# A change to a kernel

A Trainium2 kernel in Tile for eight cores. Each change is traced through the code before it is run; then its result is given, and at the end why.

## The inputs

From the reference program:

~~~python
D_MODEL = 2048
BATCH = 1
SEQ = 256
DEPTH = 1
HEAD_DIM = 128
N_HEADS_DSA = 8
N_HEADS_MOBA = 8
KV_LATENT = 256
IDX_HEADS = 16
IDX_DIM = 64
DSA_TOPK_MAX = 256
MOBA_BLOCK = 256
MOBA_TOPK_MAX = 3
N_MEM = 256
N_HEADS_MEM = 4
D_FF = -(-8 * D_MODEL // (3 * 256)) * 256
ATTN_Q_BLOCK = 128
MOBA_Q_BLOCK = 64
DSA_WIDTH = N_HEADS_DSA * HEAD_DIM
MOBA_WIDTH = N_HEADS_MOBA * HEAD_DIM
MEM_WIDTH = N_HEADS_MEM * HEAD_DIM
SPLIT_SIZES = (DSA_WIDTH, KV_LATENT, IDX_HEADS * IDX_DIM, IDX_DIM, IDX_HEADS,
               MOBA_WIDTH, MOBA_WIDTH, MOBA_WIDTH, D_MODEL, D_MODEL)
IN_WIDTH = sum(SPLIT_SIZES)
ALPHA = (2.0 * DEPTH) ** 0.25
BETA = (8.0 * DEPTH) ** -0.25
LN_EPS = 1e-5
kernel_name = 'hybrid_dsa_moba_gated_deepnorm'
_drawn_inputs = setup_float32
def setup_float32(seed: int = 0) -> dict:
    key = jax.random.key(0)
    ks = jax.random.split(key, 20)
    f32 = jnp.float32
    def nrm(k, shape, scale):
        return jax.random.normal(k, shape, f32) * scale
    v_off = sum(SPLIT_SIZES[:7])
    col_scale = jnp.ones((IN_WIDTH,), f32).at[v_off:v_off + MOBA_WIDTH].set(BETA)
    kv_scale = jnp.ones((2 * MEM_WIDTH,), f32).at[MEM_WIDTH:].set(BETA)
    return {
        'x': nrm(ks[0], (BATCH, SEQ, D_MODEL), 1.0),
        'mem': nrm(ks[1], (BATCH, N_MEM, D_MODEL), 1.0),
        'w_in': nrm(ks[2], (DEPTH, D_MODEL, IN_WIDTH), D_MODEL ** -0.5) * col_scale,
        'b_gate': nrm(ks[3], (DEPTH, 2, D_MODEL), 0.02),
        'kv_norm_g': 1.0 + nrm(ks[4], (DEPTH, KV_LATENT), 0.02),
        'idx_k_norm_g': 1.0 + nrm(ks[5], (DEPTH, IDX_DIM), 0.02),
        'idx_k_norm_b': nrm(ks[6], (DEPTH, IDX_DIM), 0.02),
        'w_uk': nrm(ks[7], (DEPTH, N_HEADS_DSA, HEAD_DIM, KV_LATENT), HEAD_DIM ** -0.5),
        'w_uv': nrm(ks[8], (DEPTH, N_HEADS_DSA, KV_LATENT, HEAD_DIM), BETA * KV_LATENT ** -0.5),
        'w_o_dsa': nrm(ks[9], (DEPTH, DSA_WIDTH, D_MODEL), BETA * DSA_WIDTH ** -0.5),
        'w_o_moba': nrm(ks[10], (DEPTH, MOBA_WIDTH, D_MODEL), BETA * MOBA_WIDTH ** -0.5),
        'w_out': nrm(ks[11], (DEPTH, D_MODEL, D_MODEL), BETA * D_MODEL ** -0.5),
        'w_q_mem': nrm(ks[12], (DEPTH, D_MODEL, MEM_WIDTH), D_MODEL ** -0.5),
        'w_kv_mem': nrm(ks[13], (DEPTH, D_MODEL, 2 * MEM_WIDTH), D_MODEL ** -0.5) * kv_scale,
        'w_o_mem': nrm(ks[14], (DEPTH, MEM_WIDTH, D_MODEL), BETA * MEM_WIDTH ** -0.5),
        'w_ffn_in': nrm(ks[15], (DEPTH, D_MODEL, 2 * D_FF), BETA * D_MODEL ** -0.5),
        'w_ffn_out': nrm(ks[16], (DEPTH, D_FF, D_MODEL), BETA * D_FF ** -0.5),
        'ln_g': 1.0 + nrm(ks[17], (DEPTH, 3, D_MODEL), 0.02),
        'ln_b': nrm(ks[18], (DEPTH, 3, D_MODEL), 0.02),
    }
def setup_float32(seed=0):
    import zlib
    import numpy as np
    out = dict(_drawn_inputs(seed))
    spreads = {}
    factors = {'b_gate': 8.0, 'kv_norm_g': 8.0, 'idx_k_norm_g': 8.0, 'idx_k_norm_b': 8.0}
    for name, (base, spread) in spreads.items():
        noise = np.random.default_rng([zlib.crc32(name.encode()), seed]).standard_normal(out[name].shape)
        drawn = base * np.exp(spread * noise) if base else spread * noise
        out[name] = __import__('jax').numpy.asarray(drawn.astype(out[name].dtype))
    for name, factor in factors.items():
        out[name] = (out[name] * factor).astype(out[name].dtype)
    return out
def setup_inputs():
    return {k: jnp.asarray(v).astype(jnp.bfloat16) for k, v in setup_float32(0).items()}
~~~

## The kernel

This version passes the check below. Parts that the changes do not touch are left out, as marked.

~~~python
import contextlib
import numpy as np
import ml_dtypes
from concourse import mybir
import concourse.bass as bass
BF = mybir.dt.bfloat16
F32 = mybir.dt.float32
ALU = mybir.AluOpType
ACT = mybir.ActivationFunctionType
AX = mybir.AxisListType
G8 = [list(range(8))]
ALPHA = 2.0 ** 0.25
EPS = 1e-5
NEG = -1e30
TAKEN = -3e38
SCALE = 128.0 ** -0.5
def input_shard_spec():
    return {}
def _consts():
# ... lines 20 to 27 left out
    p = np.arange(128)
    for i in range(8):
        selq[i, p % 8 == i] = 1.0
    perm = np.zeros((128, 128), np.float32)
    perm[p, 8 * (p % 16) + p // 16] = 1.0
    cb = np.concatenate([eye, np.ones((128, 32), np.float32), dm[0], dm[1], selq, perm], 1)
    selr = np.zeros((128, 8, 128), np.float32)
    for c in range(8):
        for q in range(16):
            selr[q::16, c, 8 * q + c] = 1.0
# ... lines 38 to 44 stand in the diff
    pc[:, :, 5] = -0.5
    causal = np.zeros((8, 32, 256), np.float32)
    for c in range(8):
        j = c % 4
        pc[c, :, 0] = 2.0 ** -(2 * j + 1)
        pc[c, :, 1] = 2.0 ** -(2 * j + 2)
        pc[c, :, 2] = 1.0 if c >= 4 else 0.0
        pc[c, :, 3] = 0.0 if c >= 4 else 1.0
        for i in range(32):
            tt = 128 * (i // 16) + 16 * c + i % 16
            causal[c, i, tt + 1:] = NEG
    return (cb.astype(ml_dtypes.bfloat16), selr.reshape(128, 1024).astype(ml_dtypes.bfloat16),
            cf, pc, causal)
def kernel(tc, ins, outs):
    nc = tc.nc
    V, A, P, S, T = nc.vector, nc.scalar, nc.gpsimd, nc.sync, nc.tensor
    pid = nc.partition_id()
    isd = pid // 4
    half = pid % 2
    cb_np, selr_np, cf_np, pc_np, ca_np = _consts()
    t_cb = nc.inline_tensor(cb_np, name="t_cb")
    t_selr = nc.inline_tensor(selr_np, name="t_selr")
    t_cf = nc.inline_tensor(cf_np, name="t_cf")
    t_pc = nc.inline_tensor(pc_np, name="t_pc")
    t_ca = nc.inline_tensor(ca_np, name="t_ca")
    x = ins["x"][0]
    w_in = ins["w_in"][0].rearrange("(k p) c -> p k c", p=128)
    kview = lambda ap: ap.rearrange("(k p) c -> p k c", p=128)
    own2 = lambda ap: ap.rearrange("(r k p) c -> r p k c", p=128, k=2)[bass.ds(pid, 1)].rearrange("a p k c -> (a p) k c")
    def load(eng, out, in_, after=None):
        d = eng.dma_start(out, in_)
        for a in ([] if after is None else after if isinstance(after, list) else [after]):
            tc.add_manual_dep(d.ins, a.ins.name,
                              mybir.DependencyInfo(mybir.DependencyClass.Sync, mybir.DependencyReason.DATA),
                              reason="order of loads and exchanges")
        return d
    with contextlib.ExitStack() as stack:
        sb = stack.enter_context(tc.sbuf_pool(name="sb", bufs=1))
        wk = stack.enter_context(tc.sbuf_pool(name="wk", bufs=2))
# ... lines 84 to 87 left out
        def ps(name, dt=F32):
            return pp.tile([128, 512 if dt == F32 else 1024], dt, tag="ps", name=name)
        def rsqrt(out, in_, scale):
            n = out.shape[0]
            A.activation(out, in_, ACT.Ln, bias=eps[0:n], scale=scale)
            return A.activation(out, out, ACT.Exp, scale=-0.5)
        def exchange(name, o, i, **kw):
            with tc.collective(replica_groups=G8, shared_outs=[o], sems=1, stream=name) as cc:
                inc = cc.remote_dma_broadcast_einops(o, i, remote_sem=cc.sems[0], **kw)
                cc.wait_inc(cc.sems[0], inc, acquire=[o])
        stack.enter_context(tc.manual_schedule(engines={mybir.EngineType.PE, mybir.EngineType.DVE, mybir.EngineType.SP, mybir.EngineType.Activation}))
        wz = sb.tile([128, 512], BF, name="wz")
        V.memset(wz[:], 0.0)
        wps = pwarm.tile([128, 512], F32, name="wps")
        def warm(n):
            for _ in range(n):
                T.matmul(wps[:], wz[:, 0:128], wz[:], start=True, stop=True)
        A.preload_act_table_set("natural_log_exp_and_others")
        onef = sb.tile([8, 128], F32, name="onef")
        V.memset(onef[:], 1.0 / 2048)
# ... lines 108 to 111 left out
        wb = [ea.tile([128, 16, 256], BF, name=f"wb{i}") for i in range(3)]
        wga = ea.tile([128, 16, 512], BF, name="wga")
        idt = sb.tile([128, 160], BF, name="idt")
        A.dma_start(idt[:], t_cb[:, 0:160])
# ... lines 116 to 118 left out
            (A if i % 2 else S).dma_start(xn[:, :, 512 * i:512 * i + 512], xv[:, :, 512 * i:512 * i + 512])
        pc = sb.tile([128, 6], F32, name="pc")
        eps = pc[:, 4:5]
        A.dma_start(pc[:], t_pc[bass.ds(pid, 1)].rearrange("a p c -> (a p) c"))
        prk = ea.tile([2, 128], BF, name="prk")
        for j in range(2):
            A.dma_start(prk[0:1, 64 * j:64 * j + 64], ins["idx_k_norm_g"][:, :])
        jj = pid % 4
        off1 = S.snap(jj * 256 + 3408 - isd * 2128)
        off2 = S.snap(jj * 256 + 2384 - isd * 2384)
# ... lines 129 to 140 stand in the diff
        P.dma_start(prm[0:32, :], ins["ln_g"][0, 0:2].rearrange("a (r c) -> (a r) c", c=128))
        P.dma_start(prm[32:64, :], ins["ln_b"][0, 0:2].rearrange("a (r c) -> (a r) c", c=128))
        P.dma_start(prm[64:96, :], ins["b_gate"][0].rearrange("a (r c) -> (a r) c", c=128))
        P.dma_start(prm[96:98, :], ins["kv_norm_g"][0].rearrange("(r c) -> r c", c=128))
        ca = ea.tile([32, 256], F32, name="ca")
        P.dma_start(ca[:], t_ca[bass.ds(pid, 1)].rearrange("a p c -> (a p) c"))
        idb = idt[:, 0:128]
        oneb = idt[:, 128:129]
        idf = cfa[:, 0:32]
        selhw = cfa[:, 32:64]
        warm(6)
        xT = ea.tile([128, 16, 256], BF, name="xT")
        for g in range(4):
            px = ps(f"px{g}", BF)
            for kk in range(4):
                for t in range(2):
                    T.transpose(px[:, 256 * kk + 128 * t:256 * kk + 128 * t + 128],
                                xn[:, t, 512 * g + 128 * kk:512 * g + 128 * kk + 128], idb)
            for hf, cp in ((0, V.tensor_copy), (1, A.copy)):
# ... lines 160 to 162 left out
        for k in range(16):
            for c in range(2):
                T.matmul(pb1[c][:, 0:256], wb[0][:, k, 128 * c:128 * c + 128], xT[:, k, :], start=k == 0, stop=k == 15)
        xoT = ea.tile([128, 16, 32], BF, name="xoT")
        V.tensor_copy(xoT[:].rearrange("p k (b q) -> p k b q", b=2),
                      xT[:].rearrange("p k (b s q) -> p k b s q", b=2, s=8)[:, :, :, bass.ds(pid, 1), :].rearrange("p k b s q -> p k b (s q)"))
        qcp = []
        for c in range(2):
            for ho in range(2):
# ... lines 172 to 174 left out
                qcp.append((V.tensor_copy if c == 0 else A.copy)(dst, src))
        qr = sb.tile([128, 8, 128], F32, name="qr", tag="qr")
        exchange("qx", qr[:], qs[:].rearrange("p s a c t -> p s (a c t)"), rearrange="R p S f -> S p R f")
        qT = ea.tile([128, 2, 256], BF, name="qT")
        pb2 = [ps(f"pb2{c}") for c in range(2)]
        def block2(c, k0, k1):
            for k in range(k0, k1):
                T.matmul(pb2[c][:, 0:256], wb[1][:, k, 128 * c:128 * c + 128], xT[:, k, :], start=k == 0, stop=k == 15)
            if k1 == 16:
                A.mul(qT[:, c, :], pb2[c][:, 0:256], SCALE)
        pt = ps("pt", BF)
# ... lines 186 to 193 stand in the diff
        st6 = ea.tile([32, 6], F32, name="st6")
        mv = ea.tile([32, 2], F32, name="mv")
        rs = ea.tile([32, 1], F32, name="rs")
        V.bn_stats(st6[:], pkw[0:32, 0:64])
        V.bn_aggr(mv[:], st6[:])
        rsqrt(rs[:], mv[:, 1:2], 1.0)
        kn2 = ea.tile([32, 2, 64], F32, name="kn2")
# ... lines 201 to 207 stand in the diff
        kcp = V.tensor_scalar(ksnd[:], pkT[:, 0:32], kgc[:, 0:1], kgc[:, 1:2], ALU.mult, ALU.add)
        kall = sb.tile([128, 256], F32, name="kall")
        exchange("kx", kall[:], ksnd[:], repeat="R p (b q) -> S p (b R q)", sizes=dict(b=2))
        pcol = sb.tile([128, 98], F32, name="pcol")
        V.tensor_copy(pcol[:], pt[:, 0:98])
        wsc = ea.tile([128, 4], F32, name="wsc")
        for ho in range(2):
            for hh in range(2):
                b0 = 64 * ho + 32 * hh
# ... lines 217 to 224 stand in the diff
        S.dma_start(wuk[:], ins["w_uk"][0, bass.ds(hoff, 2)].rearrange("h p c -> p h c"))
        wuv = ea.tile([128, 2, 2, 128], BF, name="wuv")
        for h in range(2):
            S.dma_start(wuv[:, :, h, :], ins["w_uv"][0, bass.ds(hoff + h, 1)].rearrange("a (k p) d -> p (a k) d", p=128))
        cb = ea.tile([128, 512], BF, name="cb")
        S.dma_start(cb[:], t_cb[:, 160:672])
        dm = [cb[:, 0:256], cb[:, 256:512]]
        c256 = S.snap(pid * 256)
        for g in range(2):
# ... lines 234 to 239 stand in the diff
        hb = sb.tile([128, 4], F32, name="hb")
        V.tensor_scalar(hb[:], own[:, 8:12], -1.0, None, ALU.mult)
        own_gb1 = sb.tile([128, 2, 2], BF, name="own_gb1")
        V.tensor_copy(own_gb1[:, :, 0], own[:, 0:2])
        V.tensor_copy(own_gb1[:, :, 1], own[:, 4:6])
        ab = sb.tile([128, 8], F32, name="ab")
        V.tensor_scalar(ab[:, 4:6], own[:, 0:2], ALPHA, None, ALU.mult)
        V.tensor_scalar(ab[:, 6:8], own[:, 4:6], ALPHA, None, ALU.mult)
        V.tensor_tensor(ab[:, 0:2], ab[:, 4:6], own[:, 2:4], ALU.mult)
        V.tensor_tensor(ab[:, 2:4], ab[:, 6:8], own[:, 2:4], ALU.mult)
        sI = sb.tile([128, 3, 128], BF, name="sI")
# ... lines 251 to 257 stand in the diff
            T.matmul(p_[:, 0:256], qr[:, 4 + j, :], kall[:], start=True, stop=True)
            rl = wk.tile([128, 256], F32, name="rl", tag="wa")
            A.activation(rl[:], p_[:, 0:256], ACT.Relu)
            if j == 0:
# ... lines 262 to 272 stand in the diff
            m8 = wk.tile([32, 8], F32, name="m8")
            V.max(m8[:], sc[:])
            V.match_replace(sc[:], m8[:], sc[:], TAKEN)
        msn = ea.tile([32, 256], BF, name="msn")
        mlast = V.tensor_scalar(msn[:], sc[:], -2e38, NEG, ALU.is_gt, ALU.mult)
        msk = sb.tile([128, 2, 256], BF, name="msk")
        exchange("mx", msk[:], msn[:], repeat="R (b p) f -> S (R p) b f", sizes=dict(b=2))
        wo = [sb.tile([128, 8, 256], BF, name=f"wo{i}") for i in range(2)]
        load(S, wo[0][:], kview(ins["w_o_moba"][0])[:, :, bass.ds(c256, 256)], after=mlast)
        S.dma_start(wo[1][:], kview(ins["w_o_dsa"][0])[:, :, bass.ds(c256, 256)])
        wout = sb.tile([128, 16, 256], BF, name="wout")
        for h in range(2):
            S.dma_start(wout[:, 8 * h:8 * h + 8, :], kview(ins["w_out"][0])[:, 8 * h:8 * h + 8, bass.ds(c256, 256)])
        w1b = sb.tile([128, 16, 896], BF, name="w1b")
        wf = kview(ins["w_ffn_in"][0])
        wfo = ins["w_ffn_out"][0]
        f0 = S.snap(pid * 704)
        def load_w1b(u, h, after=None):
            k = slice(4 * h, 4 * h + 4)
            load(S, w1b[:, k, 448 * u:448 * u + 448], wf[:, k, bass.ds(f0 + 5632 * u + 256, 448)], after=after)
# ... lines 293 to 297 left out
        for t in range(2):
            p_ = ps(f"pb3{t}")
            for k in range(16):
                T.matmul(p_[:, 0:256], xT[:, k, 128 * t:128 * t + 128], wb[2][:, k, :], start=k == 0, stop=k == 15)
            junk = wk.tile([128, 256], F32, name="junk", tag="wa")
            A.activation(junk[:], p_[:, 0:256], ACT.Square, accum_out=ssq[:, t:t + 1])
            rsqrt(rsc[:, t:t + 1], ssq[:, t:t + 1], 1.0 / 256)
            A.mul(rsc[:, t:t + 1], rsc[:, t:t + 1], pc[:, 2:3])
            A.mul(cn[:, t, :], p_[:, 0:256], rsc[:, t:t + 1])
            A.mul(vm[:, t, :], p_[:, 0:256], pc[:, 3:4])
        gt = sb.tile([128, 2, 2, 256], F32, name="gt")
        pgt = {}
        def gate(g, c, k0, k1):
            if k0 == 0:
                pgt[g, c] = ps(f"pgt{g}{c}")
            p_ = pgt[g, c]
            for k in range(k0, k1):
                T.matmul(p_[:, 0:256], wga[:, k, 256 * g + 128 * c:256 * g + 128 * c + 128], xT[:, k, :], start=k == 0, stop=k == 15)
            if k1 == 16:
                A.activation(gt[:, g, c, :], p_[:, 0:256], ACT.Exp, bias=hb[:, 2 * g + c:2 * g + c + 1], scale=-1.0)
        pw = ps("pw", BF)
        for h in range(2):
            for c in range(2):
                T.transpose(pw[:, 256 * h + 128 * c:256 * h + 128 * c + 128], wuk[:, h, 128 * c:128 * c + 128], idb)
        wukT = ea.tile([128, 2, 2, 128], BF, name="wukT")
        A.copy(wukT[:].rearrange("p h c d -> p (h c d)"), pw[:, 0:512])
        gate(0, 0, 0, 10)
        pcT = ps("pcT", BF)
        for t in range(2):
            for c in range(2):
                T.transpose(pcT[:, 256 * c + 128 * t:256 * c + 128 * t + 128], cn[:, t, 128 * c:128 * c + 128], idb)
        for c in range(2):
            A.mul(cnT[:, c, :], pcT[:, 256 * c:256 * c + 256], pcol[:, 96 + c:97 + c])
# ... lines 331 to 333 left out
        for h in range(2):
            p_ = ps(f"pk{h}")
            for c in range(2):
                T.matmul(p_[:, 0:256], wukT[:, h, c, :], cnT[:, c, :], start=c == 0, stop=False)
            T.matmul(p_[:, 0:256], idb, kTm[:, h, :], start=False, stop=True)
            A.copy(kT[:, h, :], p_[:, 0:256])
# ... lines 340 to 358 left out
        def soft_max(h):
            for t in range(2):
# ... lines 361 to 363 left out
                V.tensor_reduce(nm[:, i:i + 1], d, AX.X, ALU.max, negate=True)
                A.activation(pr[h][:, 128 * t:128 * t + n], d, ACT.Exp, bias=nm[:, i:i + 1], accum_out=sm[:, i:i + 1])
        def soft_n(h, t):
            i = 2 * h + t
            d = pr[h][:, 128 * t:128 * t + 128 * (t + 1)]
            V.reciprocal(sm[:, i:i + 1], sm[:, i:i + 1])
            V.tensor_scalar(d, d, sm[:, i:i + 1], None, ALU.mult)
        def soft_t(h):
            pT = ps(f"pT{h}", BF)
            for i in range(3):
                T.transpose(pT[:, 128 * i:128 * i + 128], pr[h][:, 128 * i:128 * i + 128], idb)
            V.tensor_copy(prT[h][:], pT[:, 0:384])
        def att(h):
# ... lines 377 to 379 left out
            o = A.copy(oT[:, h, :], o_[:, 0:256])
            exchange(f"ox{h}", oa[h][:], oT[:, h, :], repeat="R p f -> S p R f")
            return o
        def gate_fin(g):
            V.tensor_scalar(gt[:, g], gt[:, g], 1e38, 1.0, ALU.min, ALU.add)
            A.activation(gt[:, g], gt[:, g], ACT.Ln)
            A.activation(gt[:, g], gt[:, g], ACT.Exp, scale=-1.0)
        ksd = sb.tile([128, 8, 512], BF, name="ksd", tag="snd")
        krv = sb.tile([128, 8, 512], BF, name="krv", tag="rcv")
        ksv = ksd[:].rearrange("p (h j) f -> p h j f", j=2)
        kvl = [None]
        def mem_k(h):
            p_ = ps(f"pmk{h}")
            for c in range(2):
                T.matmul(p_[:, 0:256], wkv[:, c, 128 * h:128 * h + 128], mT[:, c, :], start=c == 0, stop=c == 1)
            A.copy(ksv[:, h, 0, 0:256], p_[:, 0:256])
            P.tensor_copy(ksv[:, h, 1, 0:256], ksv[:, h, 0, 0:256])
        def mem_v(t):
            p_ = ps(f"pmv{t}")
            for c in range(2):
                T.matmul(p_[:], mT[:, c, 128 * t:128 * t + 128], wkv[:, c, 512:1024], start=c == 0, stop=c == 1)
            for j, cp in ((0, A.copy), (1, V.tensor_copy)):
                kvl[0] = cp(ksv[:, :, j, 256 + 128 * t:384 + 128 * t], p_[:].rearrange("p (h d) -> p h d", h=4))
        soft_max(0)
        soft_max(1)
        for t in range(2):
            p_ = ps(f"pv{t}")
            for c in range(2):
                T.matmul(p_[:, 0:256], cnT[:, c, 128 * t:128 * t + 128], wuv[:, c, :, :].rearrange("p h d -> p (h d)"), start=c == 0, stop=False)
            T.matmul(p_[:, 0:256], idb, vm[:, t, :], start=False, stop=True)
            A.copy(vv[:, t, :], p_[:, 0:256])
        gate(0, 1, 4, 14)
        soft_n(0, 0)
        soft_n(0, 1)
        soft_t(0)
        gate(0, 1, 14, 16)
        gate(1, 0, 0, 6)
        soft_n(1, 0)
        soft_n(1, 1)
        att(0)
# ... lines 420 to 429 stand in the diff
        xw = sb.tile([128, 2, 256], F32, name="xw")
        P.tensor_scalar(xw[:], xT[:, bass.ds(pid * 2, 2), :], ALPHA, None, ALU.mult)
        xwg = sb.tile([128, 2, 256], F32, name="xwg")
        for c in range(2):
            P.tensor_scalar(xwg[:, c, :], xw[:, c, :], own[:, c:c + 1], None, ALU.mult)
        early.close()
        la = stack.enter_context(tc.sbuf_pool(name="la", bufs=1, reuse_waits="tile"))
        w2 = la.tile([128, 6, 2048], BF, name="w2")
        w1a = la.tile([128, 16, 512], BF, name="w1a")
# ... lines 439 to 445 stand in the diff
        for h in range(2):
            if h == 1:
                pm = ps("pm", BF)
                for c in range(2):
                    for t in range(2):
                        T.transpose(pm[:, 256 * c + 128 * t:256 * c + 128 * t + 128], mo[:, t, 128 * c:128 * c + 128], idb)
                mT = sb.tile([128, 2, 256], BF, name="mT")
                A.copy(mT[:].rearrange("p c t -> p (c t)"), pm[:, 0:512])
            for c in range(2):
# ... lines 455 to 457 left out
        for c in range(2):
            t1 = wk.tile([128, 256], F32, name="mt1", tag="wa")
            t2 = wk.tile([128, 256], F32, name="mt2", tag="wb")
            V.tensor_tensor(t1[:], pab[c][0][:, 0:256], gt[:, 1, c, :], ALU.mult)
            V.tensor_tensor(t2[:], pab[c][1][:, 0:256], gt[:, 0, c, :], ALU.mult)
            mgl = V.tensor_tensor(mg[:, c, :], t1[:], t2[:], ALU.add)
            exchange(f"mg{c}", ma[c][:], mg[:, c, :], repeat="R p f -> S p R f")
        wq = sb.tile([128, 2, 512], BF, name="wq")
        load(S, wq[:], own2(ins["w_q_mem"][0]), after=mgl)
        for h in range(4):
            mem_k(h)
        for t in range(2):
            mem_v(t)
# ... lines 471 to 477 stand in the diff
        for j in range(2):
            V.tensor_copy(z1g[:, :, j, 128:130], own_gb1[:])
        py = [ps(f"py{c}") for c in range(2)]
        for hf in range(2):
            for c in range(2):
                for r in range(8):
# ... lines 484 to 495 stand in the diff
                T.matmul(p2[:], onef[:], sa[:], start=True, stop=True)
            else:
                for i in range(2):
                    T.matmul(p2[:], oneh[:], sa[:, i, :], start=i == 0, stop=i == 1)
            return p2
        def stat_full(name, p2):
            mu = sb.tile([128, 256], F32, name="mu" + name)
            rst = sb.tile([128, 256], F32, name="rst" + name)
            muc = A.mul(mu[:], p2[:, 0:256], -1.0)
            A.square(rst[:], p2[:, 0:256])
            V.tensor_tensor(rst[:], p2[:, 256:512], rst[:], ALU.subtract)
            rsqrt(rst[:], rst[:], 1.0)
            return mu, rst, muc
        qlast = [None, None]
        qsd = la.tile([128, 8, 130], BF, name="qsd")
        pq = [ps(f"pq{h}") for h in range(4)]
        psta = ps("psta")
        for c in range(2):
            jt = lambda a: a.rearrange("p (j t) -> p j t", j=2)
            V.tensor_tensor(z1[:, c, :], xw[:, c, :], py[c][:, 0:256], ALU.add)
            V.scalar_tensor_tensor(z1g[:, c, :, 0:128], jt(py[c][:, 0:256]), own[:, c:c + 1], jt(xwg[:, c, :]), ALU.mult, ALU.add)
            A.copy(zb[:, c, 0, :], z1[:, c, :])
            A.square(zb[:, c, 1, :], z1[:, c, :])
# ... lines 519 to 559 stand in the diff
        smm = sb.tile([128, 1], F32, name="smm_")
# ... lines 561 to 585 stand in the diff
            T.matmul(om_[:, 0:128], kvm[:, 256 + 128 * i:384 + 128 * i], pmT[:, 128 * i:128 * i + 128], start=i == 0, stop=i == 1)
        om = sb.tile([128, 128], BF, name="om_s")
# ... lines 588 to 594 stand in the diff
        za = [sb.tile([128, 8, 258], BF, name=f"za{c}", tag=f"big{c}") for c in range(2)]
        for c in range(2):
            P.tensor_copy(za[c][:, :, 256:258].rearrange("p r g -> p g r"),
                          pcol[:, 0:64].rearrange("p (g l r c) -> p l c g r", g=2, l=2, c=2)[:, 1, c])
        warm(5)
        pwm = [ps(f"pwm{c}") for c in range(2)]
        for c in range(2):
            for h in range(4):
                T.matmul(pwm[c][:, 0:256], wom[:, h, 128 * c:128 * c + 128], oma[:, 2 * h:2 * h + 2, :].rearrange("p j t -> p (j t)"), start=h == 0, stop=h == 3)
        pstb = ps("pstb")
        for c in range(2):
            V.scalar_tensor_tensor(z2g[:, c, :], pwm[c][:, 0:256], own[:, 2 + c:3 + c], x1g[:, c, :], ALU.mult, ALU.add)
# ... lines 607 to 644 stand in the diff
        def fev(p_):
            bw = wk.tile([128, 2], F32, name="bw")
            A.copy(bw[:], p_[:, 256:258])
            t1 = wk.tile([128, 256], F32, name="ft1", tag="wa")
            V.scalar_tensor_tensor(t1[:], mu2[:], bw[:, 0:1], p_[:, 0:256], ALU.mult, ALU.add)
            V.tensor_tensor(t1[:], t1[:], rst2[:], ALU.mult)
            return t1, bw
        def wcol(m, u):
            if m < 2:
                return lambda k: w1a[:, k, 256 * u + 128 * m:256 * u + 128 * m + 128]
            return lambda k: w1b[:, k, 448 * u + 128 * (m - 2):448 * u + 128 * (m - 2) + 128]
        def fout(m, pg_, pu_):
            tg, bg = fev(pg_)
            sg = wk.tile([128, 256], F32, name="sg", tag="wb")
            A.activation(sg[:], tg[:], ACT.Silu, bias=bg[:, 1:2])
# ... lines 660 to 666 stand in the diff
        mu2, rst2, _ = stat_full("b", stat_bcast("b", sa2))
        fout(0, pg0, pu0)
        def ftile(m):
            pp2 = []
            for u in range(2):
                p_ = ps(f"pf{'gu'[u]}{m}")
                for hf in range(2):
                    fmm(p_, wcol(m, u), hf)
                pp2.append(p_)
            fout(m, *pp2)
        ftile(1)
        x2t = la.tile([128, 2, 256], F32, name="x2t", tag="x1")
        x2s = la.tile([128, 2, 256], BF, name="x2s")
        for c in range(2):
            P.tensor_tensor(x2t[:, c, :], z2[:, c, :], mu2[:], ALU.add)
            P.tensor_tensor(x2t[:, c, :], x2t[:, c, :], rst2[:], ALU.mult)
            P.tensor_scalar(x2t[:, c, :], x2t[:, c, :], own[:, 2 + c:3 + c], own[:, 6 + c:7 + c], ALU.mult, ALU.add)
            P.tensor_scalar(x2s[:, c, :], x2t[:, c, :], ALPHA, None, ALU.mult)
# ... lines 685 to 689 left out
        for b in range(2):
            for c in range(2):
                T.transpose(px2[:, 256 * b + 128 * c:256 * b + 128 * c + 128], x2s[:, c, 128 * b:128 * b + 128], idb)
        x2k = la.tile([128, 512], BF, name="x2k")
        A.copy(x2k[:], px2[:, 0:512])
        x2r = sb.tile([128, 512], BF, name="x2r")
        exchange("x2", x2r[:], x2k[:], rearrange="R (S q) f -> S (R q) f")
# ... lines 697 to 700 left out
        sg = wk.tile([128, 256], F32, name="sgt", tag="wb")
        A.activation(sg[64:128, :], tt[0:64, :], ACT.Silu, bias=bt[0:64, 1:2])
        V.scalar_tensor_tensor(hT[64:128, 5, :], tt[64:128, :], bt[64:128, 1:2], sg[64:128, :], ALU.add, ALU.mult)
        g3 = la.tile([128, 2, 256], BF, name="g3")
        p_ = ps("pg3")
        T.matmul(p_[:], cq[:], g3r[:].rearrange("p a f -> p (a f)"), start=True, stop=True)
        A.copy(g3[:].rearrange("p a f -> p (a f)"), p_[:])
# ... lines 708 to 714 left out
        z3 = [None, None]
        fsl = [None]
        def fo_mm(b, e0, e1, last_apart=False, hook=None):
            pf = {e: ps(f"pf{b}{e}") for e in range(e0, e1)}
            for part in ((0, 5), (5, 6)) if last_apart else ((0, 6),):
                for e in range(e0, e1):
                    for i in range(*part):
                        if hook is not None and i == 3:
                            hook()
                        T.matmul(pf[e][:, 0:256], hT[:, korder[i], 128 * b:128 * b + 128], w2[:, korder[i], 256 * e:256 * e + 256], start=i == 0, stop=i == 5)
            for e in range(e0, e1):
                fsl[0] = (A.copy if e % 2 == 0 else V.tensor_copy)(fs[:, b, 256 * e:256 * e + 256], pf[e][:, 0:256])
        def fo_x(b, e0, e1):
            f = slice(256 * e0, 256 * e1)
            exchange(f"fx{b}{e0}", frt[:, b, f], fs[:, b, f], rearrange="R (S q) f -> S (R q) f")
        def z_mm(b, e0, e1):
            if z3[b] is None:
                z3[b] = ps(f"z3{b}")
                T.matmul(z3[b][:, 0:256], perm[:], x2r[:, 256 * b:256 * b + 256], start=True, stop=False)
            for e in range(e0, e1):
# ... lines 735 to 752 stand in the diff
            V.scalar_tensor_tensor(yb[:], y3[:], r3[:, 0:1], g3[:, 1, :], ALU.mult, ALU.add)
            return yb
        def store(b, yb):
            with tc.collective(replica_groups=G8, shared_outs=[yo[b][:]], sems=2, stream=f"yx{b}") as cc:
                for i in range(2):
                    r = slice(64 * i, 64 * i + 64)
                    cc.remote_dma_broadcast_einops(yo[b][r], yb[r], remote_sem=cc.sems[i], repeat="R p f -> S p R f")
                for i in range(2):
                    cc.wait_inc(cc.sems[i], 16, acquire=[yo[b][64 * i:64 * i + 64]])
# ... lines 762 to 782 left out
        for o, i in pend:
            load(S, o, i, after=fsl[0])
# ... lines 785 to 788 left out
~~~

## The check

Each version is built for the chip and then run in the instruction-level simulator with its race detector on. The run must end, and the outputs must be finite and agree with the reference within bounds. A version can fail by a data race, a semaphore race, a deadlock, NaN or inf, wrong values, a read of memory that it has not written, or a refusal by the build. The simulator fills memory that was never written with NaN and refuses most reads of bytes that still belong to an earlier tile. Tile gives a tile its slot at its first write; tiles of one tag take their slots in the order in which the code first writes them, while other ready work may be reordered; a deadlock over slots is found when the kernel is built. The race detector takes semaphore waits and drains, with what follows from them, as order. Queue order serves between TensorE's matmuls and transposes, except in the row-tile case below; on another engine it does not order a compute instruction's write after an earlier compute instruction's read, whatever the distance. It also counts as data races, when nothing orders them, two engines on one PSUM bank and 32-partition quadrant, reads included; two matmuls from different row tiles of one tiling mode into one bank and quadrant; and two Pool instructions in which different Q7 cores both read or both write the same 16 partitions, the cores being counted from each operand's start partition. A wait on an engine's compute instruction covers its earlier compute instructions. Most reads of SBUF or PSUM bytes last written under another tensor's name are refused, padding included.

## Change 1, to the kernel above

~~~diff
--- before.py
+++ after.py
@@ -38,7 +38,7 @@
     selhw = (np.arange(128)[:, None] % 32 == np.arange(32)[None, :]).astype(np.float32)
     comb = np.zeros((128, 128), np.float32)
     for i in range(128):
-        comb[i, p // 8 == i // 8] = 1.0 / 2048
+        comb[i, p // 8 == i // 8] = 1.0 / 8
     cf = np.concatenate([eye[:, 0:32], selhw, comb], 1)
     pc = np.zeros((8, 128, 6), np.float32)
     pc[:, :, 4] = EPS
@@ -129,12 +129,11 @@
         off3 = S.snap(jj * (1 - isd) * 256 + 4432 - isd * 3408)
         for h in range(4):
             S.dma_start(wb[0][:, 4 * h:4 * h + 4, :], w_in[:, 4 * h:4 * h + 4, bass.ds(off1, 256)])
-        for j in range(2):
-            S.dma_start(prk[1:2, 64 * j:64 * j + 64], ins["idx_k_norm_b"][:, :])
-        S.dma_start(wb[1][:, 0:4, :], w_in[:, 0:4, bass.ds(off2, 256)])
         kw = ea.tile([128, 16, 80], BF, name="kw")
         S.dma_start(kw[:], w_in[:, :, 2304:2384])
-        S.dma_start(wb[1][:, 4:8, :], w_in[:, 4:8, bass.ds(off2, 256)])
+        S.dma_start(wb[1][:, 0:8, :], w_in[:, 0:8, bass.ds(off2, 256)])
+        for j in range(2):
+            P.dma_start(prk[1:2, 64 * j:64 * j + 64], ins["idx_k_norm_b"][:, :])
         cfa = sb.tile([128, 64], F32, name="cfa")
         P.dma_start(cfa[:], t_cf[:, 0:64])
         prm = ea.tile([98, 128], BF, name="prm")
@@ -186,8 +185,6 @@
         T.transpose(pt[:, 98:100], prk[:], idb[0:2, 0:2])
         kgc = ea.tile([128, 2], F32, name="kgc")
         V.tensor_copy(kgc[:], pt[:, 98:100])
-        block2(0, 0, 4)
-        block2(1, 0, 4)
         pkw = ps("pkw")
         for k in range(16):
             T.matmul(pkw[0:32, 0:80], xoT[:, k, :], kw[:, k, :], start=k == 0, stop=k == 15)
@@ -201,7 +198,7 @@
         for i in range(2):
             V.tensor_scalar(kn2[:, i, :], pkw[0:32, 0:64], mv[:, 0:1], rs[:, 0:1], ALU.subtract, ALU.mult)
         pkT = ps("pkT")
-        block2(0, 4, 6)
+        block2(0, 0, 6)
         T.transpose(pkT[:, 0:32], kn2[:].rearrange("p a d -> p (a d)"), idf[0:32, :])
         T.transpose(pt[:, 0:98], prm[:], idb[0:98, 0:98])
         ksnd = ea.tile([128, 32], F32, name="ksnd")
@@ -217,8 +214,8 @@
                 V.tensor_copy(wsc[b0:b0 + 32, :], pkw[0:32, 64:80].rearrange("p (j h) -> p h j", j=4)[:, 2 * hh + ho, :])
         for c in range(2):
             A.mul(kTm[:, c, :], pb1[c][:, 0:256], pc[:, 3:4])
-        load(S, wb[1][:, 8:16, :], w_in[:, 8:16, bass.ds(off2, 256)], after=kcp)
-        load(S, wb[2][:, 0:8, :], w_in[:, 0:8, bass.ds(off3, 256)])
+        load(S, wb[1][:, 8:16, :], w_in[:, 8:16, bass.ds(off2, 256)], after=qcp)
+        load(S, wb[2][:, 0:8, :], w_in[:, 0:8, bass.ds(off3, 256)], after=kcp)
         S.dma_start(wb[2][:, 8:16, :], w_in[:, 8:16, bass.ds(off3, 256)])
         hoff = S.snap(jj * 2)
         wuk = ea.tile([128, 2, 256], BF, name="wuk")
@@ -234,6 +231,10 @@
             for h in range(2):
                 S.dma_start(wga[:, 8 * h:8 * h + 8, 256 * g:256 * g + 256],
                             w_in[:, 8 * h:8 * h + 8, bass.ds(c256 + 5456 + 2048 * g, 256)])
+        mo = sb.tile([128, 2, 256], BF, name="mo")
+        load(S, mo[:], ins["mem"][0].rearrange("(t p) c -> p t c", p=128)[:, :, bass.ds(c256, 256)])
+        wkv = sb.tile([128, 2, 1024], BF, name="wkv")
+        S.dma_start(wkv[:], own2(ins["w_kv_mem"][0]))
         own = sb.tile([128, 12], F32, name="own")
         V.tensor_copy(own[:].rearrange("p (a c) -> p a c", c=2),
                       pcol[:, 0:96].rearrange("p (a r c) -> p a r c", a=6, c=2)[:, :, bass.ds(pid, 1), :].rearrange("p a r c -> p a (r c)"))
@@ -251,7 +252,7 @@
         for i in range(3):
             P.tensor_scalar(sI[:, i, :], idb, pc[:, i:i + 1], None, ALU.mult)
         block2(0, 6, 8)
-        block2(1, 4, 8)
+        block2(1, 0, 8)
         acc = ea.tile([128, 256], F32, name="acc")
         for j in range(4):
             p_ = ps(f"plg{j}")
@@ -262,11 +263,11 @@
                 V.tensor_scalar(acc[:], rl[:], wsc[:, 0:1], None, ALU.mult)
             else:
                 V.scalar_tensor_tensor(acc[:], rl[:], wsc[:, j:j + 1], acc[:], ALU.mult, ALU.add)
-        block2(0, 8, 12)
+        block2(0, 8, 16)
+        block2(1, 8, 10)
         psc = ps("psc")
         T.matmul(psc[0:32, 0:256], selhw, acc[:], start=True, stop=True)
-        block2(0, 12, 16)
-        block2(1, 8, 16)
+        block2(1, 10, 16)
         sc = ea.tile([32, 256], F32, name="sc")
         V.tensor_tensor(sc[:], psc[0:32, 0:256], ca[:], ALU.add)
         for r in range(8):
@@ -420,10 +421,6 @@
         soft_t(1)
         gate(1, 0, 6, 16)
         olast = att(1)
-        mo = sb.tile([128, 2, 256], BF, name="mo")
-        load(S, mo[:], ins["mem"][0].rearrange("(t p) c -> p t c", p=128)[:, :, bass.ds(c256, 256)], after=olast)
-        wkv = sb.tile([128, 2, 1024], BF, name="wkv")
-        S.dma_start(wkv[:], own2(ins["w_kv_mem"][0]))
         gate(1, 1, 0, 16)
         gate_fin(0)
         gate_fin(1)
@@ -439,7 +436,8 @@
         def load_w1a(u, h, after=None):
             k = slice(8 * h, 8 * h + 8)
             load(S, w1a[:, k, 256 * u:256 * u + 256], wf[:, k, bass.ds(f0 + 5632 * u, 256)], after=after)
-        load_w1a(0, 0)
+        load_w1a(0, 0, after=olast)
+        load_w1a(0, 1)
         mg = sb.tile([128, 2, 256], BF, name="mg")
         ma = [sb.tile([128, 8, 256], BF, name=f"ma{c}", tag=f"ma{c}") for c in range(2)]
         pab = [[ps(f"pw{c}{i}") for i in range(2)] for c in range(2)]
@@ -471,7 +469,7 @@
         exchange("kv", krv[:], ksd[:], rearrange="R p S f -> S p R f")
         wom = sb.tile([128, 4, 256], BF, name="wom")
         load(S, wom[:], kview(ins["w_o_mem"][0])[:, :, bass.ds(c256, 256)], after=kvl[0])
-        load_w1a(0, 1)
+        load_w1a(1, 0)
         z1 = la.tile([128, 2, 256], F32, name="z1")
         zb = la.tile([128, 2, 2, 256], BF, name="zb", tag="zb")
         z1g = la.tile([128, 2, 2, 130], BF, name="z1g")
@@ -484,12 +482,6 @@
                     T.matmul(py[c][:, 0:256], wout[:, 2 * r + hf, 128 * c:128 * c + 128], ma[hf][:, r, :], start=(hf == 0 and r == 0), stop=(hf == 1 and r == 7))
         def stat_mm(p1, zb_, c):
             T.matmul(p1[0:1, :], oneb, zb_[:, c, :, :].rearrange("p a t -> p (a t)"), start=c == 0, stop=c == 1)
-        def stat_send(name, p1):
-            sl = la.tile([1, 512], F32, name="sl" + name, tag="sl")
-            slc = A.copy(sl[:], p1[0:1, :])
-            sa = sb.tile([8, 512], F32, name="sa" + name, tag="sa")
-            exchange("st" + name, sa[:], sl[:], repeat="R p f -> S (R p) f")
-            return sa, slc
         def stat_bcast(name, sa):
             p2 = ps("psb" + name)
             if name == "a":
@@ -519,41 +511,50 @@
             for h in range(4):
                 T.matmul(pq[h][:, 0:260], wq[:, c, 128 * h:128 * h + 128], z1g[:, c, :, :].rearrange("p j t -> p (j t)"), start=c == 0, stop=c == 1)
             stat_mm(psta, zb, c)
-        sa1, _ = stat_send("a", psta)
-        for h in range(4):
+        def q_send(h):
             qlast[h % 2] = (V.tensor_copy, A.copy)[h % 2](qsd[:, 2 * h:2 * h + 2, :].rearrange("p j t -> p (j t)"), pq[h][:, 0:260])
+        q_send(0)
+        q_send(1)
+        sl1 = la.tile([1, 512], F32, name="sl1", tag="sl")
+        V.tensor_copy(sl1[:, 0:256], psta[0:1, 0:256])
+        A.copy(sl1[:, 256:512], psta[0:1, 256:512])
+        sa1 = sb.tile([8, 512], F32, name="sa1", tag="sa")
+        exchange("sta", sa1[:], sl1[:], repeat="R p f -> S (R p) f")
+        q_send(2)
+        q_send(3)
         qrv = sb.tile([128, 8, 130], BF, name="qrv")
         exchange("qm", qrv[:], qsd[:], rearrange="R p S f -> S p R f")
-        load_w1a(1, 0, after=qlast)
-        load_w1a(1, 1)
+        load_w1a(1, 1, after=qlast)
         load_w1b(0, 0)
+        load_w1b(0, 1)
         kvm = sb.tile([128, 512], BF, name="kvm")
+        pkv = [ps(f"pkv{i}") for i in range(2)]
         def kv_sum(i):
-            p_ = ps(f"pkv{i}")
             for r in range(8):
-                T.matmul(p_[:, 0:256], idb, krv[:, r, 256 * i:256 * i + 256], start=r == 0, stop=r == 7)
-            A.mul(kvm[:, 256 * i:256 * i + 256], p_[:, 0:256], (-SCALE, 1.0)[i])
+                T.matmul(pkv[i][:, 0:256], idb, krv[:, r, 256 * i:256 * i + 256], start=r == 0, stop=r == 7)
+        def kv_ev(i):
+            A.mul(kvm[:, 256 * i:256 * i + 256], pkv[i][:, 0:256], (-SCALE, 1.0)[i])
         kv_sum(0)
-        hv = lambda a: a.rearrange("p (j t) -> p j t", j=2)[:, bass.ds(half, 1), :].rearrange("p j t -> p (j t)")
-        p2a = stat_bcast("a", sa1)
+        kv_ev(0)
+        ph = ps("psh")
+        T.matmul(ph[:, 0:256], onef[:], sa1[:].rearrange("p (a j t) -> p a j t", a=2, j=2)[:, :, bass.ds(half, 1), :].rearrange("p a j t -> p a (j t)"), start=True, stop=True)
         rsh = sb.tile([128, 128], F32, name="rsh")
-        A.square(rsh[:], hv(p2a[:, 0:256]))
-        V.tensor_tensor(rsh[:], hv(p2a[:, 256:512]), rsh[:], ALU.subtract)
+        muh = sb.tile([128, 128], F32, name="muh")
+        A.square(rsh[:], ph[:, 0:128])
+        V.tensor_tensor(rsh[:], ph[:, 128:256], rsh[:], ALU.subtract)
+        A.copy(muh[:], ph[:, 0:128])
         rsqrt(rsh[:], rsh[:], 1.0)
         pqq = ps("pqq")
         for r in range(8):
             T.matmul(pqq[:, 0:130], idb, qrv[:, r, :], start=r == 0, stop=r == 7)
-        pqs = sb.tile([128, 130], F32, name="pqs")
-        V.tensor_copy(pqs[:], pqq[:, 0:130])
-        gw = pqs[:, 128:130]
         q1 = sb.tile([128, 128], F32, name="q1")
         qm = sb.tile([128, 128], BF, name="qm")
         gwr = sb.tile([128, 128], BF, name="gwr")
-        V.scalar_tensor_tensor(q1[:], hv(p2a[:, 0:256]), gw[:, 0:1], pqs[:, 0:128], ALU.mult, ALU.subtract)
+        V.scalar_tensor_tensor(q1[:], muh[:], pqq[:, 128:129], pqq[:, 0:128], ALU.mult, ALU.subtract)
+        V.tensor_scalar(gwr[:], wz[:, 0:128], pqq[:, 129:130], None, ALU.subtract)
         V.tensor_tensor(qm[:], q1[:], rsh[:], ALU.mult)
-        V.tensor_scalar(gwr[:], wz[:, 0:128], gw[:, 1:2], None, ALU.subtract)
+        kv_sum(1)
         sm_ = ps("smm")
-        warm(1)
         T.matmul(sm_[:, 0:256], gwr[:], kvm[:, 0:256], start=True, stop=False)
         T.matmul(sm_[:, 0:256], qm[:], kvm[:, 0:256], start=False, stop=True)
         nmm = sb.tile([128, 1], F32, name="nmm")
@@ -561,25 +562,25 @@
         V.tensor_reduce(nmm[:], sm_[:, 0:256], AX.X, ALU.max, negate=True)
         pr_ = sb.tile([128, 256], BF, name="prm_")
         A.activation(pr_[:], sm_[:, 0:256], ACT.Exp, bias=nmm[:, 0:1], accum_out=smm[:, 0:1])
-        mu1, rst1, muc = stat_full("a", p2a)
+        V.reciprocal(smm[:], smm[:])
+        V.tensor_scalar(pr_[:], pr_[:], smm[:, 0:1], None, ALU.mult)
+        kv_ev(1)
+        p2a = stat_bcast("a", sa1)
+        mu1 = sb.tile([128, 256], F32, name="mua")
+        rst1 = sb.tile([128, 256], F32, name="rsta")
+        A.mul(mu1[:], p2a[:, 0:256], -1.0)
+        A.square(rst1[:], p2a[:, 0:256])
         x1 = la.tile([128, 2, 256], F32, name="x1", tag="x1")
         x1g = la.tile([128, 2, 256], F32, name="x1g", tag="z1g")
-        for c in range(2):
-            P.tensor_tensor(x1[:, c, :], z1[:, c, :], mu1[:], ALU.add)
-            P.tensor_tensor(x1[:, c, :], x1[:, c, :], rst1[:], ALU.mult)
-        kv_sum(1)
-        V.reciprocal(smm[:], smm[:])
-        V.tensor_scalar(pr_[:], pr_[:], smm[:, 0:1], None, ALU.mult)
-        warm(4)
-        for c in range(2):
-            A.activation(x1g[:, c, :], x1[:, c, :], ACT.Identity, bias=ab[:, 2 + c:3 + c], scale=ab[:, c:c + 1])
-        for c in range(2):
-            A.activation(x1[:, c, :], x1[:, c, :], ACT.Identity, bias=ab[:, 6 + c:7 + c], scale=ab[:, 4 + c:5 + c])
         pTm = ps("pTm", BF)
         for i in range(2):
             T.transpose(pTm[:, 128 * i:128 * i + 128], pr_[:, 128 * i:128 * i + 128], idb)
         pmT = sb.tile([128, 256], BF, name="pmT")
         V.tensor_copy(pmT[:], pTm[:, 0:256])
+        V.tensor_tensor(rst1[:], p2a[:, 256:512], rst1[:], ALU.subtract)
+        rsqrt(rst1[:], rst1[:], 1.0)
+        P.tensor_tensor(x1[:, 0, :], z1[:, 0, :], mu1[:], ALU.add)
+        P.tensor_tensor(x1[:, 0, :], x1[:, 0, :], rst1[:], ALU.mult)
         warm(1)
         om_ = ps("om")
         for i in range(2):
@@ -588,7 +589,13 @@
         omc = V.tensor_copy(om[:], om_[:, 0:128])
         oma = sb.tile([128, 8, 128], BF, name="oma", tag="qr")
         exchange("om", oma[:], om[:], repeat="R p f -> S p R f")
-        load_w1b(0, 1, after=omc)
+        load_w1b(0, 2, after=omc)
+        V.tensor_tensor(x1[:, 1, :], z1[:, 1, :], mu1[:], ALU.add)
+        V.tensor_tensor(x1[:, 1, :], x1[:, 1, :], rst1[:], ALU.mult)
+        for c in range(2):
+            A.activation(x1g[:, c, :], x1[:, c, :], ACT.Identity, bias=ab[:, 2 + c:3 + c], scale=ab[:, c:c + 1])
+        for c in range(2):
+            A.activation(x1[:, c, :], x1[:, c, :], ACT.Identity, bias=ab[:, 6 + c:7 + c], scale=ab[:, 4 + c:5 + c])
         z2 = la.tile([128, 2, 256], F32, name="z2")
         zb2 = la.tile([128, 2, 2, 256], BF, name="zb2", tag="zb")
         z2g = la.tile([128, 2, 256], BF, name="z2g")
@@ -607,38 +614,8 @@
             exchange(f"z2{c}", za[c][:, :, 0:256], z2g[:, c, :], repeat="R p f -> S p R f")
         for c in range(2):
             V.tensor_tensor(z2[:, c, :], x1[:, c, :], pwm[c][:, 0:256], ALU.add)
-            A.copy(zb2[:, c, 0, :], z2[:, c, :])
-            A.square(zb2[:, c, 1, :], z2[:, c, :])
-            warm(1)
-            stat_mm(pstb, zb2, c)
-        sl2 = la.tile([1, 2, 512], BF, name="sl2", tag="sl")
-        A.copy(sl2[:, 0, :], pstb[0:1, :])
-        slb = V.tensor_tensor(sl2[:, 1, :], pstb[0:1, :], sl2[:, 0, :], ALU.subtract)
-        sa2 = sb.tile([8, 2, 512], BF, name="sa2", tag="sa")
-        exchange("stb", sa2[:], sl2[:], repeat="R p a f -> S (R p) a f")
-        load_w1b(0, 2, after=slb)
-        load_w1b(0, 3)
-        for h in range(4):
-            load_w1b(1, h)
-        for kk in range(5):
-            S.dma_start(w2[:, kk, :], wfo[bass.ds(f0 + 128 * kk, 128), :])
-        S.dma_start(w2[64:128, 5, :], wfo[bass.ds(f0 + 640, 64), :])
-        selr = la.tile([128, 8, 128], BF, name="selr")
-        S.dma_start(selr[:], t_selr[:, :].rearrange("p (a b) -> p a b", a=8))
-        comb = sb.tile([128, 128], F32, name="comb")
-        S.dma_start(comb[:], t_cf[:, 64:192])
-        perm = la.tile([128, 128], BF, name="perm")
-        S.dma_start(perm[:], t_cb[:, 800:928])
-        cq = sb.tile([8, 128], BF, name="cq")
-        S.dma_start(cq[:], t_cb[0:8, 672:800])
-        g3r = sb.tile([8, 2, 256], BF, name="g3r")
-        S.dma_start(g3r[:, 0, :], ins["ln_g"][0, 2].rearrange("(r c) -> r c", c=256))
-        S.dma_start(g3r[:, 1, :], ins["ln_b"][0, 2].rearrange("(r c) -> r c", c=256))
-        warm(1)
         hT = la.tile([128, 6, 256], BF, name="hT")
         w1t = la.tile([128, 16, 128], BF, name="w1t")
-        V.memset(w2[0:64, 5, :], 0.0)
-        V.memset(hT[0:64, 5, :], 0.0)
         def fmm(p_, wt, hf):
             for r in range(8):
                 T.matmul(p_[:, 0:258], wt(2 * r + hf), za[hf][:, r, :], start=(hf == 0 and r == 0), stop=(hf == 1 and r == 7))
@@ -660,7 +637,38 @@
             tu, bu = fev(pu_)
             V.scalar_tensor_tensor(hT[:, m, :], tu[:], bu[:, 1:2], sg[:], ALU.add, ALU.mult)
         pg0, pu0 = ps("pfg0"), ps("pfu0")
+        for c in range(2):
+            z2b = A.copy(zb2[:, c, 0, :], z2[:, c, :])
+            A.square(zb2[:, c, 1, :], z2[:, c, :])
+        load_w1b(0, 3, after=z2b)
+        warm(3)
+        stat_mm(pstb, zb2, 0)
         fmm(pg0, wcol(0, 0), 0)
+        stat_mm(pstb, zb2, 1)
+        sl2 = la.tile([1, 2, 512], BF, name="sl2", tag="sl")
+        A.copy(sl2[:, 0, :], pstb[0:1, :])
+        slb = V.tensor_tensor(sl2[:, 1, :], pstb[0:1, :], sl2[:, 0, :], ALU.subtract)
+        sa2 = sb.tile([8, 2, 512], BF, name="sa2", tag="sa")
+        exchange("stb", sa2[:], sl2[:], repeat="R p a f -> S (R p) a f")
+        load_w1b(1, 0, after=slb)
+        for h in range(1, 4):
+            load_w1b(1, h)
+        for kk in range(5):
+            S.dma_start(w2[:, kk, :], wfo[bass.ds(f0 + 128 * kk, 128), :])
+        S.dma_start(w2[64:128, 5, :], wfo[bass.ds(f0 + 640, 64), :])
+        selr = la.tile([128, 8, 128], BF, name="selr")
+        S.dma_start(selr[:], t_selr[:, :].rearrange("p (a b) -> p a b", a=8))
+        comb = sb.tile([128, 128], F32, name="comb")
+        S.dma_start(comb[:], t_cf[:, 64:192])
+        perm = la.tile([128, 128], BF, name="perm")
+        S.dma_start(perm[:], t_cb[:, 800:928])
+        cq = sb.tile([8, 128], BF, name="cq")
+        S.dma_start(cq[:], t_cb[0:8, 672:800])
+        g3r = sb.tile([8, 2, 256], BF, name="g3r")
+        S.dma_start(g3r[:, 0, :], ins["ln_g"][0, 2].rearrange("(r c) -> r c", c=256))
+        S.dma_start(g3r[:, 1, :], ins["ln_b"][0, 2].rearrange("(r c) -> r c", c=256))
+        V.memset(w2[0:64, 5, :], 0.0)
+        V.memset(hT[0:64, 5, :], 0.0)
         fmm(pu0, wcol(0, 1), 0)
         fmm(pg0, wcol(0, 0), 1)
         fmm(pu0, wcol(0, 1), 1)
@@ -735,18 +743,25 @@
                 T.matmul(z3[b][:, 0:256], selr[:, e, :], frt[:, b, 256 * e:256 * e + 256], start=False, stop=e == 7)
         pend = []
         m2 = [la.tile([128, 2], F32, name=f"m2{b}") for b in range(2)]
+        epc = la.tile([128, 2], F32, name="epc")
+        V.memset(epc[:, 0:1], 0.0)
+        V.memset(epc[:, 1:2], EPS)
+        pe = [None, None]
         def norm_a(b):
-            jk = wk.tile([128, 256], F32, name="jk", tag="wa")
-            V.tensor_reduce(m2[b][:, 0:1], z3[b][:, 0:256], AX.X, ALU.add)
-            A.activation(jk[:], z3[b][:, 0:256], ACT.Square, accum_out=m2[b][:, 1:2])
+            pe[b] = ps(f"pe{b}")
+            T.matmul(pe[b][:, 0:2], comb[:], epc[:], start=True, stop=False)
+            s6 = wk.tile([128, 6], F32, name="s6")
+            V.bn_stats(s6[:], z3[b][:, 0:256])
+            V.bn_aggr(m2[b][:], s6[:])
+            V.scalar_tensor_tensor(m2[b][:, 1:2], m2[b][:, 0:1], m2[b][:, 0:1], m2[b][:, 1:2], ALU.mult, ALU.add)
         def norm_b(b):
-            pe = ps(f"pe{b}")
-            T.matmul(pe[:, 0:2], comb[:], m2[b][:], start=True, stop=True)
-            me = wk.tile([128, 2], F32, name="me")
-            V.tensor_copy(me[:], pe[:, 0:2])
+            me = pe[b]
+            T.matmul(me[:, 0:2], comb[:], m2[b][:], start=False, stop=True)
+            nsq = wk.tile([128, 1], F32, name="nsq")
+            V.tensor_scalar(nsq[:], me[:, 0:1], me[:, 0:1], -1.0, ALU.mult, ALU.mult)
             r3 = wk.tile([128, 1], F32, name="r3")
-            V.scalar_tensor_tensor(r3[:], me[:, 0:1], me[:, 0:1], me[:, 1:2], ALU.mult, ALU.subtract)
-            rsqrt(r3[:], r3[:], -1.0)
+            A.activation(r3[:], me[:, 1:2], ACT.Ln, bias=nsq[:, 0:1])
+            A.activation(r3[:], r3[:], ACT.Exp, scale=-0.5)
             y3 = la.tile([128, 256], F32, name=f"y3{b}")
             yb = la.tile([128, 256], BF, name=f"yb{b}")
             V.scalar_tensor_tensor(y3[:], z3[b][:, 0:256], me[:, 0:1], g3[:, 0, :], ALU.subtract, ALU.mult)
~~~

### Trace

1. Inventory, in order.
   - `comb` becomes 1/8.
   - The second `prk` row moves to the Pool queue, and `wb[1][:, 0:8]` becomes one load after `kw`.
   - The `block2` pieces move, so the first writes of `pb2[0]` and `pb2[1]` come later.
   - The `wb[1]` and `wb[2]` loads wait on `qcp` and `kcp`.
   - `mo` and `wkv` load earlier.
   - The `w1a` and `w1b` pieces are reordered.
   - `stat_send` goes; `sl1` is filled by two engines, between `q_send` calls.
   - `kv_sum` is split into `kv_sum` and `kv_ev`.
   - `ph` (bank "psh") and `muh` replace the half views of `p2a`; `pqs` goes.
   - The `x1` work moves and is split between Pool and Vector.
   - `pstb`, `pg0` and the late loads are interleaved.
   - `norm_a` and `norm_b` use `bn_stats`, `epc` and an accumulating bank `pe[b]`.

2. Early loads. Is every byte of `prk` still written? Row 0 comes from `A.dma_start`, row 1 from two `P.dma_start` calls at columns 0:64 and 64:128. `T.transpose(pt[:, 98:100], prk[:], ...)` reads the same tile, so Tile orders it after all four. `wb[1]` gets k 0:8 and then 8:16, which is all 16.

3. `block2` coverage. For c=0 the calls are 0–6, 6–8, 8–16; for c=1 they are 0–8, 8–10, 10–16. Each has `start` once at k=0 and `stop` once at k=15, and `A.mul(qT...)` runs once per c. `psc` falls inside the c=1 group but is another tile, hence another bank, so its start flag clears nothing of `pb2[1]`.

4. Can the new waits on SP close a cycle? `after=qcp` needs the copies of `pb1`, which need `wb[0]` and `xT`, all issued earlier. `kcp` needs `pkT`, and PE reaches that after `block2(0, 0, 6)`, which needs k 0:6 of `wb[1]`, issued earlier. The later `wb[1][8:16]` is needed only at `block2(0, 8, 16)`. No cycle.

5. `mo` and `wkv` lose `after=olast`; both are sb tiles with their own names, and their readers remain later. The wait moves to `load_w1a(0, 0, after=olast)`. `olast` comes from `att(1)`, before it, and needs no later SP load. The `w1a` calls are (0,0), (0,1), (1,0), (1,1). The `w1b` calls are (0,0), (0,1), (0,2), (0,3), (1,0) to (1,3). All pieces precede `wcol` reads on the SP queue, and `omc`, `z2b` and `slb` do not depend on the loads they hold back.

6. `sl1`: Vector reads `psta[0:1, 0:256]` and Scalar reads `psta[0:1, 256:512]`, one bank and one quadrant. The Trainium skill's PSUM page counts two such reads as a collision. Is there an order? Both name the tile `psta`, and Tile serializes same-bank accesses by two engines within a tensor. That is the order. The 512 columns are all written before `exchange("sta", ...)`.

7. `q_send(0..3)` fills rows 0:2, 2:4, 4:6, 6:8 of `qsd`. At the end `qlast` holds the h=2 Vector copy and the h=3 Scalar copy. `exchange("qm")` follows all four.

8. PSUM rotation. The pool's count is left out. First writes run: `py` (2), `pq` (4) with `psta`, then `pkv0`, `psh`, `pqq`, `pkv1`, `smm`, `psba`, `pTm`, `om`. The `py` banks are freed by the z1/z1g operations and the `pq` banks by `q_send`, all ahead of `pkv0`'s use in each queue. `pkv0` is freed by `kv_ev(0)`, and `pkv1` by `kv_ev(1)`, which on Scalar follows the `sm_` exponent; PE has by then issued `sm_` with no slot awaited beyond. `pkv[1]` is called early but takes its slot at its own matmul.

9. `ph`. `sa1` viewed as (a j t) is [8,2,2,128]; the `half` slice and regroup give [8,2,128], 256 columns. Columns 0:128 are the means and 128:256 the mean squares, since `onef` holds 1/2048. `A.square`, the subtract and `rsqrt` give the inverse deviation. One doubt: the output `ph[:, 0:256]` is flat while the moving operand has two free dims that cannot merge, with a register offset on PE. The element counts agree and steps along a partition are ordinary access-pattern dims; whether the builder compares shapes instead of counts is not printed. This stays a risk, not a finding.

10. `q1`: tensor inputs are `muh` (SBUF) and `pqq[:, 0:128]` (PSUM), with pointer scalar `pqq[:, 128:129]`. The same page allows one PSUM tensor input and does not count pointer scalars. The value is mu·gw − q, as before. `gwr` is 0 − `pqq[:, 129:130]`, as before. `wz` is zeroed at the start.

11. `kvm`: half 0 is written by `kv_ev(0)` before `sm_`, half 1 by `kv_ev(1)` before `om_`. `mu1` is −mean, `rst1` is E[z²]−mean², then `rsqrt`; this repeats the removed `stat_full("a", ...)` under the same sb names.

12. `x1[:, 0]` on Pool and `x1[:, 1]` on Vector are disjoint, both read `z1`, `mu1`, `rst1` after their writers. `x1g` is computed before `x1` is overwritten, in Scalar order, with Tile tracking the cross-engine reads. Both Pool operations start at partition 0, so each core keeps its own 16 partitions. `x1g` feeds `z2g` below it.

13. Second norm. `stat_mm(pstb, zb2, 0)`, `fmm(pg0, ..., 0)`, `stat_mm(pstb, zb2, 1)` alternate over two banks, so the open groups do not meet. PE waits for `za[0]`, from `z20`, before "stb" can be sent; every core sends `z20` from `z2g`, ahead of that, so cores do not block one another. `sa2` shares tag "sa" with `sa1`, whose last reader is the `p2a` matmul, long past. `comb`, `perm`, `selr`, `cq` and `g3r` are still loaded before their readers.

14. `norm_a`: `comb` sums 8 partitions times 1/8. The first matmul yields 0 and EPS in `pe[b]`. `bn_aggr` gives mean and variance over 256; the `scalar_tensor_tensor` makes mean² + variance. The second matmul, `start=False`, adds onto set bits: mean, and E[z²]+EPS. `nsq` is −mean², so Ln sees variance + EPS and Exp with −0.5 gives the inverse root. The old formula was the same with 1/2048. `comb` is used nowhere else in the printed lines.

15. Does holding `pe[b]` from `norm_a` to `norm_b` exhaust banks? The callers are left out. The banks of `fo_mm` free themselves by copies; `z3` and `pe` add at most four.

16. Operands in `norm_b`: `y3` has one PSUM tensor `z3[b]`, a PSUM pointer scalar and SBUF `g3`; legal. Vector and Scalar both read `pe[b]`, serialized by the tile. Growth is small: `muh` 512 bytes against `pqs` 520 removed, `epc` 8, `s6` tens.

17. Weighing: no order, value or initialization fault survives. The riskiest new access is the PE read of `sa1` through a register-selected two-dim view; its 256 elements match `ph[:, 0:256]`. The next is the shared read of `psta`, closed by Tile's tracking within one tile. The forecast is a pass, with a build refusal as the main alternative.

Verdict before the run: it passes the check (chance of passing: 83 in 100).

### Result

The version passed the check.

## Why change 1 passed

A near version read memory that it had not written, or went out of bounds:

~~~text
concourse.bass_interp.WorkerFailure: Worker process crashed during simulation: 1 (exit code 1), 2 (exit code 1), 3 (exit code 1), 4 (exit code 1), 5 (exit code 1), 6 (exit code 1), 7 (exit code 1), 8 (exit code 1)
Worker 1 raised RuntimeError: Attempt to read data for sbuf tensor w1b_446 (id: 65) accessed memory that's uninitialized
(The other workers' errors are in this exception's `raised`, and on stderr.)
~~~

From that version to this one:

~~~diff
--- before.py
+++ after.py
@@ -590,4 +590,5 @@
         oma = sb.tile([128, 8, 128], BF, name="oma", tag="qr")
         exchange("om", oma[:], om[:], repeat="R p f -> S p R f")
+        load_w1b(0, 2, after=omc)
         V.tensor_tensor(x1[:, 1, :], z1[:, 1, :], mu1[:], ALU.add)
         V.tensor_tensor(x1[:, 1, :], x1[:, 1, :], rst1[:], ALU.mult)
~~~

The easiest thing to lose here was one piece of `w1b`, a `[128, 16, 896]` tile filled by eight calls of `load_w1b(u, h)`. Each writes `k = 4h:4h+4`, columns `448u:448u+448`. The change takes `load_w1b(0, 2, after=slb)`, `load_w1b(0, 3)` and the `(1, h)` loop out of the old block and spreads the pieces: `(0, 0)` and `(0, 1)` after `qlast`, `load_w1b(0, 2, after=omc)` after the "om" exchange, `load_w1b(0, 3, after=z2b)`, then `(1, 0)` to `(1, 3)` from `slb` on. That is four values of h for both u, so all 16 k of both halves are written.

The near version lacks only `load_w1b(0, 2, after=omc)`. Then `w1b[:, 8:12, 0:448]` has no writer, although `wcol(m, 0)` with `m >= 2` reads `w1b` at every k, these four included. The simulator reported `w1b_446` as "uninitialized". It does not name the reading instruction; likely it is the first such `fmm` of the `hf` 0 pass, at k = 8. The calls of `ftile` beyond 1 are left out.

The deciding rule, that most reads of never-written bytes are refused, comes from the check and the message. On a chip the stale bytes would enter the result (not run).

The trace in hindsight. Step 5 decided it by listing all eight `w1b` pieces, `(0,2)` among them, though it did not set them against the bytes that `wcol` reads, and step 17 ranked other accesses as riskiest.

False, step 4: "needed only at `block2(0, 8, 16)`"; `block2(1, 8, 10)` and `block2(1, 10, 16)` read those k too.

False, step 5: "`mo` and `wkv` lose `after=olast`"; only the `mo` load carried it. Also "All pieces precede `wcol` reads": `fmm(pg0, wcol(0, 0), 0)` stands before `load_w1b(1, 0, after=slb)`; it reads `w1a`, so nothing breaks.

Steps 8 and 15 rested on the left-out pool count and callers. The pass settles the build's acceptance of the `sa1` view (step 9) and the bank rotation.

To carry over. When a change scatters the piecewise loads of one tile over new places, list every piece's index range and check that together they cover each byte later read.
